# RG-LRU layer: evacuating the output-gate projection one block ahead into a separate raw tile before the GELU

A Trainium2 kernel in raw Bass, reviewed for correctness before it was run.

## The reference

~~~python
import jax
import jax.numpy as jnp
from jax import lax
import numpy as np
D_MODEL = 1024
BATCH = 1
SEQ = 128
DEPTH = 2
DEC_BATCH = 1
DEC_SEQ = 1024
PAST_LEN = 128
GRID_W = 64
N_EVEN = (DEPTH + 1) // 2
N_ODD = DEPTH // 2
EPS = 1e-6
RET_HEADS = 4
RET_DK = 128
RET_DV = 128
RET_CHUNK = 128
ROPE_BASE = 10000.0
GMLP_GROUPS = 4
GMLP_CH = 128
GMLP_CHUNK = 128
AB_SPLITS = (RET_HEADS * RET_DK, RET_HEADS * RET_DK, RET_HEADS * RET_DV, RET_HEADS * RET_DV, GMLP_GROUPS * GMLP_CH, GMLP_GROUPS * GMLP_CH)
AB_IN = sum(AB_SPLITS)
AB_OUT = RET_HEADS * RET_DV + GMLP_GROUPS * GMLP_CH
D_RNN = D_MODEL
LRU_BLOCKS = 8
LRU_BS = D_RNN // LRU_BLOCKS
LRU_C = 8.0
CONV_W = 4
CONV_PAD_L = 2
CONV_PAD_R = 1
D_FF = 4 * D_MODEL
kernel_name = 'hybrid_retention_gmlp_rglru_dit_step'
def rmsnorm(x, g):
    xf = x.astype(jnp.float32)
    y = xf * lax.rsqrt(jnp.mean(xf * xf, axis=-1, keepdims=True) + EPS)
    return (y * g.astype(jnp.float32)).astype(x.dtype)
def to_heads(t, n_heads):
    b, l, _ = t.shape
    return t.reshape(b, l, n_heads, -1).transpose(0, 2, 1, 3)
def axial_rope(t):
    length = t.shape[2]
    pos = jnp.arange(length)
    row = (pos // GRID_W).astype(jnp.float32)
    col = (pos % GRID_W).astype(jnp.float32)
    half = t.shape[-1] // 2
    nf = half // 2
    inv_freq = ROPE_BASE ** (-jnp.arange(nf, dtype=jnp.float32) / nf)
    def rot(xa, p):
        ang = p[:, None] * inv_freq[None, :]
        cos, sin = jnp.cos(ang), jnp.sin(ang)
        x1, x2 = xa[..., :nf], xa[..., nf:]
        return jnp.concatenate([x1 * cos - x2 * sin, x1 * sin + x2 * cos], axis=-1)
    tf = t.astype(jnp.float32)
    return jnp.concatenate([rot(tf[..., :half], row), rot(tf[..., half:], col)], axis=-1)
def retention_dir(q, k, v, log_gamma, s0, exclusive):
    b, h, l, dk = q.shape
    dv = v.shape[-1]
    c = RET_CHUNK
    nc = l // c
    qc = q.reshape(b, h, nc, c, dk)
    kc = k.reshape(b, h, nc, c, dk)
    vc = v.reshape(b, h, nc, c, dv)
    i = jnp.arange(c, dtype=jnp.float32)
    off = 1.0 if exclusive else 0.0
    expo = i[:, None] - i[None, :] - off
    lg = log_gamma[:, None, None]
    intra_decay = jnp.where(expo >= 0.0, jnp.exp(lg * jnp.maximum(expo, 0.0)), 0.0)
    scores = jnp.einsum('bhncd,bhnjd->bhncj', qc, kc) * intra_decay[None, :, None]
    o = jnp.einsum('bhncj,bhnje->bhnce', scores, vc)
    k_decay = jnp.exp(log_gamma[:, None] * (c - 1.0 - i)[None, :])
    chunk_kv = jnp.einsum('bhnjd,bhnje->nbhde', kc * k_decay[None, :, None, :, None], vc)
    g_chunk = jnp.exp(log_gamma * c)[None, :, None, None]
    def step(s, kv):
        return g_chunk * s + kv, s
    s_final, s_prev = lax.scan(step, s0, chunk_kv)
    q_decay = jnp.exp(log_gamma[:, None] * (i + 1.0 - off)[None, :])
    o = o + jnp.einsum('bhncd,nbhde->bhnce', qc * q_decay[None, :, None, :, None], s_prev)
    return o.reshape(b, h, l, dv), s_final
def retention_bidir(q, k, v, gate, lg_f, lg_b, s0_f, s0_b):
    o_f, s_f = retention_dir(q, k, v, lg_f, s0_f, False)
    o_b, s_b = retention_dir(jnp.flip(q, 2), jnp.flip(k, 2), jnp.flip(v, 2), lg_b, s0_b, True)
    o = o_f + jnp.flip(o_b, 2)
    mu = jnp.mean(o, axis=-1, keepdims=True)
    var = jnp.mean(jnp.square(o - mu), axis=-1, keepdims=True)
    o = (o - mu) * lax.rsqrt(var + EPS)
    b, h, l, dv = o.shape
    o = o.transpose(0, 2, 1, 3).reshape(b, l, h * dv)
    return jax.nn.silu(gate.astype(jnp.float32)) * o, s_f, s_b
def chunk_gmlp(u, v, ws, bs):
    b, l, _ = u.shape
    nc = l // GMLP_CHUNK
    u = jax.nn.gelu(u.astype(jnp.float32))
    vf = jax.nn.gelu(v.astype(jnp.float32)).reshape(b, nc, GMLP_CHUNK, GMLP_GROUPS, GMLP_CH)
    vf = vf * lax.rsqrt(jnp.mean(vf * vf, axis=-1, keepdims=True) + EPS)
    s = jnp.einsum('gpq,bnqgc->bnpgc', ws.astype(jnp.float32), vf) + bs.astype(jnp.float32).T[None, None, :, :, None]
    return u * s.reshape(b, l, GMLP_GROUPS * GMLP_CH)
def centred_dwconv(x, w, bias):
    l = x.shape[1]
    xp = jnp.pad(x, ((0, 0), (CONV_PAD_L, CONV_PAD_R), (0, 0)))
    out = bias
    for j in range(CONV_W):
        out = out + xp[:, j:j + l, :] * w[j]
    return out
def block_diag_linear(x, w, bias):
    b, l, _ = x.shape
    y = jnp.einsum('blnc,ncd->blnd', x.reshape(b, l, LRU_BLOCKS, LRU_BS), w)
    return y.reshape(b, l, D_RNN) + bias
def linear_scan(a, bx, h0):
    def combine(e1, e2):
        a1, b1 = e1
        a2, b2 = e2
        return a1 * a2, a2 * b1 + b2
    a_cum, b_cum = lax.associative_scan(combine, (a, bx), axis=1)
    h = a_cum * h0[:, None, :] + b_cum
    return h, h[:, -1, :]
def rg_lru_dir(xc, wa, ba, wx, bx, lam, h0):
    r = jax.nn.sigmoid(block_diag_linear(xc, wa, ba))
    ig = jax.nn.sigmoid(block_diag_linear(xc, wx, bx))
    log_a = -LRU_C * r * jax.nn.softplus(-lam)
    a = jnp.exp(log_a)
    mult = jnp.sqrt(-jnp.expm1(2.0 * log_a))
    return linear_scan(a, mult * (ig * xc), h0)
def setup_inputs(seed: int = 0) -> dict:
    key = jax.random.key(seed)
    keys = list(jax.random.split(key, 40))
    def nrm(shape, scale):
        return scale * jax.random.normal(keys.pop(), shape, jnp.float32)
    f32 = jnp.float32
    ret_base = jnp.asarray(np.log(2.0 ** (5 + np.arange(RET_HEADS)) - 1.0), f32)
    a0 = jax.random.uniform(keys.pop(), (N_ODD, 2, D_RNN), f32, 0.9, 0.999)
    s0 = a0 ** (1.0 / LRU_C)
    return {
        'x_prompt': nrm((BATCH, SEQ, D_MODEL), 1.0),
        'x_sample': nrm((DEC_BATCH, DEC_SEQ, D_MODEL), 1.0),
        'c': nrm((DEC_BATCH, D_MODEL), 1.0),
        'c_ctx': nrm((D_MODEL,), 1.0),
        'state_ret_fwd': nrm((DEC_BATCH, N_EVEN, RET_HEADS, RET_DK, RET_DV), 0.3),
        'state_ret_bwd': nrm((DEC_BATCH, N_EVEN, RET_HEADS, RET_DK, RET_DV), 0.3),
        'state_lru_fwd': nrm((DEC_BATCH, N_ODD, D_RNN), 0.5),
        'state_lru_bwd': nrm((DEC_BATCH, N_ODD, D_RNN), 0.5),
        'mod_w': nrm((DEPTH, D_MODEL, 6 * D_MODEL), D_MODEL ** -0.5),
        'mod_b': nrm((DEPTH, 6 * D_MODEL), 0.01),
        'norm_mix': 1.0 + nrm((DEPTH, D_MODEL), 0.02),
        'norm_mlp': 1.0 + nrm((DEPTH, D_MODEL), 0.02),
        'mlp_w1': nrm((DEPTH, D_MODEL, D_FF), D_MODEL ** -0.5),
        'mlp_w2': nrm((DEPTH, D_FF, D_MODEL), D_FF ** -0.5),
        'ab_w_in': nrm((N_EVEN, D_MODEL, AB_IN), D_MODEL ** -0.5),
        'ab_w_out': nrm((N_EVEN, AB_OUT, D_MODEL), AB_OUT ** -0.5),
        'ret_decay_fwd': ret_base[None, :] + nrm((N_EVEN, RET_HEADS), 0.05),
        'ret_decay_bwd': ret_base[None, :] + nrm((N_EVEN, RET_HEADS), 0.05),
        'gmlp_ws': nrm((N_EVEN, GMLP_GROUPS, GMLP_CHUNK, GMLP_CHUNK), GMLP_CHUNK ** -0.5),
        'gmlp_bs': 1.0 + nrm((N_EVEN, GMLP_GROUPS, GMLP_CHUNK), 0.1),
        'lru_w_in': nrm((N_ODD, D_MODEL, 2 * D_RNN), D_MODEL ** -0.5),
        'lru_conv_w': nrm((N_ODD, CONV_W, D_RNN), CONV_W ** -0.5),
        'lru_conv_b': nrm((N_ODD, D_RNN), 0.01),
        'lru_gate_a_w': nrm((N_ODD, 2, LRU_BLOCKS, LRU_BS, LRU_BS), LRU_BS ** -0.5),
        'lru_gate_a_b': nrm((N_ODD, 2, D_RNN), 0.01),
        'lru_gate_x_w': nrm((N_ODD, 2, LRU_BLOCKS, LRU_BS, LRU_BS), LRU_BS ** -0.5),
        'lru_gate_x_b': nrm((N_ODD, 2, D_RNN), 0.01),
        'lru_lambda': jnp.log(s0) - jnp.log1p(-s0),
        'lru_w_out': nrm((N_ODD, D_RNN, D_MODEL), D_RNN ** -0.5),
        'final_norm': 1.0 + nrm((D_MODEL,), 0.02),
    }
def reference(x_prompt, x_sample, c, c_ctx, state_ret_fwd, state_ret_bwd, state_lru_fwd, state_lru_bwd,
              mod_w, mod_b, norm_mix, norm_mlp, mlp_w1, mlp_w2,
              ab_w_in, ab_w_out, ret_decay_fwd, ret_decay_bwd, gmlp_ws, gmlp_bs,
              lru_w_in, lru_conv_w, lru_conv_b, lru_gate_a_w, lru_gate_a_b, lru_gate_x_w, lru_gate_x_b,
              lru_lambda, lru_w_out, final_norm):
    f32 = jnp.float32
    ab_cuts = np.cumsum(AB_SPLITS)[:-1].tolist()
    def trunk(x, cond, ret_f0, ret_b0, lru_f0, lru_b0, latent):
        ret_f, ret_b, lru_f, lru_b = [], [], [], []
        for l in range(DEPTH):
            mod = (jax.nn.silu(cond.astype(f32)) @ mod_w[l].astype(f32) + mod_b[l].astype(f32))[:, None, :]
            sh1, sc1, g1, sh2, sc2, g2 = jnp.split(mod, 6, axis=-1)
            h = rmsnorm(x, norm_mix[l]).astype(f32) * (1.0 + sc1) + sh1
            if l % 2 == 0:
                e = l // 2
                q, k, v, g, u, vv = jnp.split(h @ ab_w_in[e].astype(f32), ab_cuts, axis=-1)
                q = to_heads(q, RET_HEADS)
                k = to_heads(k, RET_HEADS) * (RET_DK ** -0.5)
                v = to_heads(v, RET_HEADS)
                if latent:
                    q, k = axial_rope(q), axial_rope(k)
                o_ret, s_f, s_b = retention_bidir(
                    q, k, v, g,
                    jax.nn.log_sigmoid(ret_decay_fwd[e].astype(f32)),
                    jax.nn.log_sigmoid(ret_decay_bwd[e].astype(f32)),
                    ret_f0[:, e].astype(f32), ret_b0[:, e].astype(f32))
                o_gm = chunk_gmlp(u, vv, gmlp_ws[e], gmlp_bs[e])
                mix = jnp.concatenate([o_ret, o_gm], axis=-1) @ ab_w_out[e].astype(f32)
                ret_f.append(s_f)
                ret_b.append(s_b)
            else:
                o = l // 2
                gate_in, x_in = jnp.split(h @ lru_w_in[o].astype(f32), 2, axis=-1)
                xc = centred_dwconv(x_in, lru_conv_w[o].astype(f32), lru_conv_b[o].astype(f32))
                h_f, s_f = rg_lru_dir(xc, lru_gate_a_w[o, 0].astype(f32), lru_gate_a_b[o, 0].astype(f32),
                                      lru_gate_x_w[o, 0].astype(f32), lru_gate_x_b[o, 0].astype(f32),
                                      lru_lambda[o, 0].astype(f32), lru_f0[:, o].astype(f32))
                h_b, s_b = rg_lru_dir(jnp.flip(xc, 1), lru_gate_a_w[o, 1].astype(f32), lru_gate_a_b[o, 1].astype(f32),
                                      lru_gate_x_w[o, 1].astype(f32), lru_gate_x_b[o, 1].astype(f32),
                                      lru_lambda[o, 1].astype(f32), lru_b0[:, o].astype(f32))
                mix = (jax.nn.gelu(gate_in) * (h_f + jnp.flip(h_b, 1))) @ lru_w_out[o].astype(f32)
                lru_f.append(s_f)
                lru_b.append(s_b)
            x = x + (g1 * mix).astype(x.dtype)
            h = rmsnorm(x, norm_mlp[l]).astype(f32) * (1.0 + sc2) + sh2
            ff = jnp.square(jax.nn.relu(h @ mlp_w1[l].astype(f32))) @ mlp_w2[l].astype(f32)
            x = x + (g2 * ff).astype(x.dtype)
        y = rmsnorm(x, final_norm)
        return y, jnp.stack(ret_f, axis=1), jnp.stack(ret_b, axis=1), jnp.stack(lru_f, axis=1), jnp.stack(lru_b, axis=1)
    bp = x_prompt.shape[0]
    zero_ret = jnp.zeros((bp, N_EVEN, RET_HEADS, RET_DK, RET_DV), f32)
    zero_lru = jnp.zeros((bp, N_ODD, D_RNN), f32)
    y_prompt, new_ret_fwd, new_ret_bwd, new_lru_fwd, new_lru_bwd = trunk(
        x_prompt, c_ctx[None, :], zero_ret, zero_ret, zero_lru, zero_lru, False)
    y_sample = trunk(x_sample, c, state_ret_fwd, state_ret_bwd, state_lru_fwd, state_lru_bwd, True)[0]
    return (y_prompt, y_sample, new_ret_fwd, new_ret_bwd, new_lru_fwd, new_lru_bwd)
_drawn_inputs = setup_inputs
def setup_inputs(seed=0):
    import zlib
    import numpy as np
    out = dict(_drawn_inputs(seed))
    spreads = {}
    factors = {'state_ret_fwd': 17.697,
     'state_ret_bwd': 16.827,
     'state_lru_fwd': 10.744,
     'state_lru_bwd': 11.884,
     'norm_mlp': 3.297,
     'lru_conv_b': 3.758,
     'lru_gate_a_b': 41.792,
     'lru_gate_x_b': 26.639,
     'final_norm': 23.162,
     'norm_mix': 3.048}
    for name, (base, spread) in spreads.items():
        noise = np.random.default_rng([zlib.crc32(name.encode()), seed]).standard_normal(out[name].shape)
        drawn = base * np.exp(spread * noise) if base else spread * noise
        out[name] = jnp.asarray(drawn.astype(out[name].dtype))
    for name, factor in factors.items():
        out[name] = (out[name] * factor).astype(out[name].dtype)
    return out
~~~

## The kernel before

This version passed the check below.

Parts that the change does not touch are left out, as marked.

~~~python
from contextlib import ExitStack
import numpy as np
import concourse.bass as bass
from concourse import mybir
F32 = mybir.dt.float32
F32R = mybir.dt.float32r
ALU = mybir.AluOpType
ACT = mybir.ActivationFunctionType
ds = bass.ds
P = 128
D_MODEL = 1024
LAT = 1024
CTX = 128
TOK = LAT + CTX
BANKS = 3
CH = TOK // BANKS
NCH = TOK // P
LCH = LAT // P
KT = D_MODEL // P
D_FF = 4 * D_MODEL
HEADS = 4
HD = HEADS * P
LRU_C = 8.0
EPS = 1e-6
GRID_W = 64
ROPE_BASE = 10000.0
GRP = 4
GROUPS = D_FF // P // GRP
MODS = 6 * KT
SH1, SC1, G1, SH2, SC2, G2 = (n * KT for n in range(6))
SECTIONS = (1, 2, 0, 3, 5, 4)
R_MODB, R_NMIX, R_NMLP = 0, 96, 112
R_CONVW, R_CONVB, R_GA, R_GX, R_LAM, R_LF, R_LB, R_FN, R_C = (
    128 + n for n in (0, 32, 40, 56, 72, 88, 96, 104, 112))
C_ID, C_DF, C_DB, C_MF, C_MB, C_QF, C_QB, C_KF, C_KB = 0, 128, 256, 384, 512, 640, 768, 896, 897
C_ALL = 898
HEAD_UNITS, HEAD_ITEMS, HEAD_MINIS, HEAD_MODS = 6, 16, 10, 8
COLS = TOK + 2
BLK_UNITS, BLK_ITEMS, BLK_MINIS = 2, 6, 4
GRP_UNITS, GRP_ITEMS, GRP_MINIS, GRP_MODS = 8, 12, 4, 6
START_ITEMS = 10
FIRST_MODS = 2 * KT
# ... lines 43 to 47 left out
AT_MIX = [Place(0, START_ITEMS, START_ITEMS), None]
AT_OUT = [AT_MIX[0].after(HEADS * HEAD_UNITS, HEADS * HEAD_ITEMS, HEADS * HEAD_MINIS), None]
AT_MLP = [AT_OUT[0].after(KT, KT, 0), None]
# ... lines 51 to 53 left out
AT_END = AT_MLP[1].after(GROUPS * GRP_UNITS, GROUPS * GRP_ITEMS, GROUPS * GRP_MINIS)
UNITS = AT_END.units
H_NORM = (0, 2 * KT, 3 * KT, 5 * KT)
H_MIX = (KT, 4 * KT)
MIX_ORDER = ((0, 1, 2, 4, 5, 6, 3, 7), tuple(range(KT)))
LATE = (2, 1)
# ... lines 60 to 70 left out
def build(nc, a):
    with ExitStack() as ctx:
# ... lines 73 to 81 left out
        TB = 4 * TOK
# ... lines 83 to 95 left out
        mod_raw = sb("mod_raw", [2, KT // 2, P])
        mod_sum = sb("mod_sum", [2, 2, P])
        t_at = [region(TB) for _ in range(10)]
        tables_at = region(4 * 2 * LAT)
        def tile_at(n, name, dtype=F32):
            return sb(name, [TOK], t_at[n], dtype)
        turned = tile_at(0, "turned")
        swapped = tile_at(1, "swapped")
        kT = tile_at(2, "kT")
        v_raw = tile_at(3, "v_raw")
        k_fwd = tile_at(4, "k_fwd")
        k_bwd = tile_at(5, "k_bwd")
        qT = tile_at(6, "qT")
        v_row = tile_at(7, "v_row")
        probs = tile_at(8, "probs")
        s_bwd = tile_at(9, "s_bwd")
        rope = sb("rope", [2, LAT], tables_at)
        sumsq = sb("sumsq", [TOK])
        rstd = sumsq
        square_start = sb("square_start", [TOK], t_at[8] + 32)
        square_out = sb("square_out", [TOK], tables_at)
        square_mlp = tile_at(8, "square_mlp")
        gained_start = [sb(f"gained_start_{n}", [COLS], t_at[m]) for n, m in enumerate((3, 7))]
        gained_out = [sb(f"gained_out_{k}", [COLS], t_at[0] + k * 4640) for k in range(KT)]
        gained_mlp = sb("gained_mlp", [COLS], tables_at)
        hid_hi = sb("hid_hi", [GRP, TOK], t_at[0], F32R)
        hid_lo = sb("hid_lo", [GRP, TOK], t_at[4], F32R)
        relu = sb("relu", [TOK], tables_at)
        relu2 = tile_at(9, "relu2")
        xc = tile_at(0, "xc")
        rate = [tile_at(1, "rate_f"), tile_at(3, "rate_b")]
        gated = [tile_at(2, "gated_f"), tile_at(4, "gated_b")]
        gelu_gate = tile_at(5, "gelu_gate")
        work = [tile_at(6, "work_f"), tile_at(7, "work_b")]
        LPAD, RPAD = 2, 1
        CTX0 = LPAD + LAT + RPAD
        xin = sb("xin", [CTX0 + LPAD + CTX + RPAD], tables_at)
        gate_w = sb("gate_w", [4, P], tables_at + 4 * 1160)
        par_rows = sb("par_rows", [2, P], t_at[0])
        ws_rows = sb("ws_rows", [HEADS, P], t_at[1])
        consts = sb("consts", [C_ALL], t_at[2])
        dec_row = sb("dec_row", [2 * HEADS], t_at[3])
        bs_row = sb("bs_row", [HEADS * P], t_at[4])
        exps = sb("exps", [2, HEADS, P], t_at[5])
        sp_z, sp_neg, sp_max, sp_exp, sp_r, sp_r2, sp_q = (
            sb(name, [24], t_at[6] + 128 * n) for n, name in enumerate(
                ("sp_z", "sp_neg", "sp_max", "sp_exp", "sp_r", "sp_r2", "sp_q")))
        ident = sb("ident", [P])
        ones = sb("ones", [P])
        mask = sb("mask", [HEADS, P])
        q_rows = sb("q_rows", [2, P])
        q_dec = sb("q_dec", [2, P])
        bs_all = sb("bs_all", [HEADS, P])
        wsT = sb("wsT", [HEADS, P])
        par = sb("par", [2 * P])
        cond = sb("cond", [2, KT])
        mod = sb("mod", [2, MODS, 2])
        gain = sb("gain", [KT, 2])
        k_dec = sb("k_dec", [2, HEADS])
        g_chunk = sb("g_chunk", [2, HEADS])
        lg = sb("lg", [2 * HEADS])
        lru_rate = sb("lru_rate", [2 * KT])
        lru_fall = sb("lru_fall", [2 * KT])
        eps = sb("eps", [1])
        s0_fwd = sb("s0_fwd", [P], t_at[1] + 4 * LAT)
        bias = sb("bias", [8, 2])
        stats = sb("stats", [NCH, 6])
# ... lines 163 to 168 left out
        psum = ctx.enter_context(nc.psum_tensor("psum", [P, 2, BANKS, 512], F32))
        mod_psum = ctx.enter_context(nc.psum_tensor("mod_psum", [P, 512], F32))
        ssq_psum = ctx.enter_context(nc.psum_tensor("ssq_psum", [P, 512], F32))
        x_spill = nc.dram_tensor("x_spill", (P, KT * TOK), F32, kind="Internal").ap()
        def sem(name):
            return ctx.enter_context(nc.semaphore(name))
# ... lines 175 to 252 left out
        def at(i, per, c):
            return c if i is None else i * per + c
        def tokens(t):
            return ((t[:, 0:LAT], 0), (t[:, LAT:TOK], 1))
        LATC = LAT // CH
        LREST = LAT - LATC * CH
# ... lines 259 to 290 left out
        N_PAR = len(par_loads)
        block = ctx.enter_context(nc.Block())
        @block.sync
        def _(sp):
            sp.nop().then_inc(state_out, 32)
            for n in range(NCH):
                src = a["x_sample"][0, n * P:(n + 1) * P, :] if n < LCH else a["x_prompt"][0]
                sp.dma_start(x_rows[:, n, :], src).then_inc(x_landed, 16)
            def load_unit(i, per, c, src):
                sp.wait_ge(split_done, at(i, per, c + 1))
                sp.sem_inc(passed, 1)
                dst = w_raw[:, c % 2, :].rearrange("p (k m) -> p k m", k=src.shape[1])
                sp.dma_start(dst, src).then_inc(raw_landed[c % 2], 16)
            def load_mod(i, per, c, layer):
                src = cols(a["mod_w"][layer], at(i, per, c - layer * MODS) * P)
                for half in range(2):
                    sp.wait_ge(mod_summed, at(i, 2 * per, 2 * (c - FIRST_MODS) + half + 1))
                    sp.sem_inc(passed, 1)
                    sp.dma_start(mod_raw[:, half], src[:, half * KT // 2:(half + 1) * KT // 2, :]).then_inc(mod_landed[half], 16)
            def cols(w, start):
                w = w[:, start:start + P] if isinstance(start, int) else w[:, ds(sp.snap(start), P)]
# ... lines 312 to 342 left out
            def head(h):
                for j, section in enumerate(SECTIONS):
                    load_unit(h, HEAD_UNITS, j, cols(a["ab_w_in"][0], h * P + section * HD))
                    if j == 2:
                        sp.wait_ge(unit_done, h * HEAD_UNITS + 1)
                        sp.dma_start(s0_fwd[:], a["state_ret_fwd"][0, 0, ds(h, 1)].rearrange("a d e -> (a d) e")).then_inc(state_in, 16)
                        sp.dma_start(chunk(s_bwd, LCH - 1), a["state_ret_bwd"][0, 0, ds(h, 1)].rearrange("a d e -> (a d) e")).then_inc(state_in, 16)
# ... lines 350 to 361 left out
            with sp.Fori(0, KT) as b:
# ... lines 363 to 365 left out
                for d in range(2):
                    for j, name in enumerate(("lru_gate_a_w", "lru_gate_x_w")):
                        src = a[name][0, d, ds(b, 1)].rearrange("a c d -> (a c) d")
                        sp.dma_start(gate_w[:, 2 * d + j, :], src).then_inc(gate_landed, 16)
            out_proj(1, a["lru_w_out"][0])
            mlp(1)
            sp.wait_ge(lru_done, 1 + KT)
            sp.dma_start(a["new_lru_fwd"][0, 0].rearrange("(b p) -> p b", p=P), lru_last[:, 0, :]).then_inc(stored, 16)
            sp.dma_start(a["new_lru_bwd"][0, 0].rearrange("(b p) -> p b", p=P), lru_last[:, 1, :]).then_inc(stored, 16)
            for n in range(NCH):
                item_out(sp, None, 0, AT_END.items + n)
                dst = a["y_sample"][0, n * P:(n + 1) * P, :] if n < LCH else a["y_prompt"][0]
                sp.dma_start(dst, y_rows[:, n, :]).then_inc(stored, 16)
            sp.wait_ge(stored, 16 * (NCH + 2))
            sp.wait_ge(state_out, 32 + 32 * HEADS)
            sp.wait_ge(x_spilled, 32)
        @block.gpsimd
        def _(pool):
# ... lines 384 to 386 left out
            def split(i, s):
                pool.wait_ge(raw_landed[s], at(i, 16, 16))
                if i is not None:
                    pool.wait_ge(unit_done, i * 2 + (s - 1))
                pool.sem_inc(passed, 1)
                pool.tensor_copy(w_hi[:, s, :], w_raw[:, s, :]).then_inc(hi_done, 1)
# ... lines 393 to 422 left out
        def _(pe):
# ... lines 424 to 502 left out
            def head(h):
# ... lines 504 to 508 left out
                def mod_col(c):
                    if c == 0:
                        pe.wait_ge(mod_read, h + 1)
                    mod_column(h, HEAD_MODS, M0 + c)
                big(0, 0).then_inc(unit_done, 1)
                big(1, 1).then_inc(unit_done, 1)
                mod_col(0)
                s = mini(2)
                pe.wait_ge(k_ready, h + 1)
                turn(s, kT).then_inc(mini_done, 1)
                big(3, 2).then_inc(unit_done, 1)
                mod_col(1)
                s = mini(4)
                pe.wait_ge(activated, at(h, HEAD_UNITS, 2))
                turn(s, v_raw).then_inc(mini_done, 1)
                mod_col(2)
                big(5, 3).then_inc(unit_done, 1)
                mod_col(3)
                s = mini(6)
# ... lines 528 to 538 left out
                last.then_inc(mini_done, 1)
                big(9, 4).then_inc(unit_done, 1)
                mod_col(4)
                s = mini(10)
# ... lines 543 to 556 left out
                turn(s, kT).then_inc(mini_done, 1)
                big(13, 5).then_inc(unit_done, 1)
                mod_col(6)
                s = mini(14)
# ... lines 561 to 568 left out
            def out_proj(l):
                order, late = MIX_ORDER[l], LATE[l]
                I, U = AT_OUT[l].items, AT_OUT[l].units
                spans = ((order[:KT - late], True), (order[KT - late:], False))
                for tiles, early in spans:
                    for c in range(2):
# ... lines 575 to 582 left out
                        if not early:
                            mm.then_inc(unit_done, 1)
                for c in range(2, KT):
                    project(None, 0, I + c, 0, U + c, width=TOK).then_inc(unit_done, 1)
            def mlp(l):
                I, U = AT_MLP[l].items, AT_MLP[l].units
                def group(g):
# ... lines 590 to 594 left out
                    for j in range(GRP):
                        waits = norm_waits(2 * l + 1) if isinstance(g, int) and g == 0 and j == 0 else (None, None)
                        project(g, GRP_ITEMS, I + j, GRP_UNITS, U + j, *waits).then_inc(unit_done, 1)
                        if j:
                            mod_col(j - 1)
# ... lines 600 to 610 left out
                    for half in range(2):
                        second(U + GRP, half, (GRP - 1,), first=False).then_inc(unit_done if half else mini_done, 1)
                    mod_col(3)
                    for j in range(1, GRP):
                        unit = U + GRP + j
                        for half in range(2):
                            take_set(g, GRP_ITEMS, I + GRP + 2 * j + half)
                            if half == 0:
                                pe.wait_ge(split_done, at(g, GRP_UNITS, unit + 3))
                            second(unit, half, range(GRP)).then_inc(unit_done if half else mini_done, 1)
                        if j > 1:
                            mod_col(2 + j)
# ... lines 623 to 631 left out
            def lru_block(b):
                waits = norm_waits(2) if isinstance(b, int) else (None, None)
                project(b, BLK_ITEMS, I1, BLK_UNITS, U1, *waits).then_inc(unit_done, 1)
                project(b, BLK_ITEMS, I1 + 1, BLK_UNITS, U1 + 1).then_inc(unit_done, 1)
                for j in range(4):
                    s = take_set(b, BLK_ITEMS, I1 + 2 + j)
# ... lines 638 to 660 left out
        def _(act):
            steps = Steps()
            for dst, src in par_loads:
                act.dma_start(dst, src).then_inc(par_landed, 16)
            item_out(act, None, 0, 0)
            act.activation(cond[:].rearrange("p c k -> p (c k)"), par[:, R_C:R_C + 2 * KT], ACT.Silu).then_inc(cond_ready, 1)
# ... lines 667 to 681 left out
            def square_tile(n, k):
                if k >= 2:
                    act.wait_ge(sq_added, n * (KT - 1) + k - 1)
                dst = sumsq if k == 0 else square(n)
                act.activation(dst[:], x[:, k, :], ACT.Square).then_inc(sq_ready, 1)
            def gain_tile(n, k):
                m = gained(n, k)
# ... lines 689 to 701 left out
            def roots(n):
                for c in range(BANKS):
                    act.wait_ge(ssq_done, BANKS * n + c + 1)
                    act.activation(rstd[:, c * CH:(c + 1) * CH], ssq_psum[:, 0:CH], ACT.Sqrt, bias=eps[:],
                                   scale=1.0 / D_MODEL).then_inc(ssq_read, 1)
            def biased(t, b, func, scale=1.0):
                for v, c in tokens(t):
                    last = act.activation(v, v, func, bias=bias[:, b, c:c + 1], scale=scale)
                return last
            def out_proj(l):
                act.wait_ge(unit_done, AT_OUT[l].units)
                for n, k in enumerate(MIX_ORDER[l]):
                    if l == 1 and n < KT - 1:
# ... lines 715 to 719 left out
                    if l == 1:
                        act.wait_ge(lru_done, 1 + KT)
                    act.activation(h_hi[:, k, 0:TOK], mix[:, k, :], ACT.Copy).then_inc(part_hi, 1)
                norm = 2 * l + 1
                for k in range(KT - 1):
                    item_out(act, None, 0, AT_OUT[l].items + k)
                    gain_tile(norm, k)
                    square_tile(norm, k)
                act.wait_ge(unit_done, AT_MLP[l].units)
                for k in range(KT):
                    if k == 2:
# ... lines 731 to 735 left out
            def mlp(l):
                I, U, M = AT_MLP[l].items, AT_MLP[l].units, AT_MLP[l].minis
                def group(g):
                    for j in range(GRP):
                        chunks = BANKS * (l * GRP * GROUPS + j)
                        for c in range(BANKS):
                            t = slice(c * CH, (c + 1) * CH)
                            if c < BANKS - 1:
                                act.wait_ge(scaled, at(g, 2 * GRP, 2 * (l * GRP * GROUPS + j) + c + 1))
                                act.activation(relu[:, t], relu[:, t], ACT.Relu, bias=bias[:, j, 0:1]).then_inc(relu_ready, 1)
                            else:
                                item_out(act, g, GRP_ITEMS, I + j)
                                act.activation(relu[:, c * CH:LAT], relu[:, c * CH:LAT], ACT.Relu, bias=bias[:, j, 0:1])
                                act.activation(relu[:, LAT:TOK], relu[:, LAT:TOK], ACT.Relu, bias=bias[:, j, 1:2]).then_inc(relu_ready, 1)
                        for c in range(BANKS):
                            t = slice(c * CH, (c + 1) * CH)
# ... lines 752 to 781 left out
            with act.Fori(0, HEADS) as h:
# ... lines 783 to 790 left out
                item_out(act, h, HEAD_ITEMS, I0)
                biased(turned, 0, ACT.Identity, float(P) ** -0.5).then_inc(activated, 1)
                act.wait_ge(activated, at(h, HEAD_UNITS, 1))
                swap().then_inc(projected, 1)
                item_out(act, h, HEAD_ITEMS, I0 + 1)
                biased(v_raw, 1, ACT.Identity).then_inc(activated, 1)
                item_out(act, h, HEAD_ITEMS, I0 + 3)
                biased(turned, 2, ACT.Identity).then_inc(activated, 1)
                act.wait_ge(activated, at(h, HEAD_UNITS, 3))
                swap().then_inc(projected, 1)
# ... lines 801 to 805 left out
                item_out(act, h, HEAD_ITEMS, I0 + 5)
                biased(v_raw, 3, ACT.Silu).then_inc(activated, 1)
                item_out(act, h, HEAD_ITEMS, I0 + 9)
                biased(kT, 4, ACT.Gelu_apprx_tanh).then_inc(activated, 1)
                mini(5)
                s = (I0 + 10) % 2
                act.activation(by_bank(qT[:]), whole(s), ACT.Copy).then_inc(read_out[s], 1)
                act.wait_ge(o_var, h + 1)
                act.activation(row_rstd[:], mean_var[:, :, 1], ACT.Sqrt, bias=eps[:]).then_inc(o_root, 1)
                mini(7)
                s = (I0 + 12) % 2
# ... lines 817 to 821 left out
                act.wait_ge(act_step, summed)
                act.activation(vf_rstd[:], vf_sum[:], ACT.Sqrt, bias=eps[:], scale=1.0 / P).then_inc(vf_root, 1)
                item_out(act, h, HEAD_ITEMS, I0 + 13)
                biased(k_fwd, 5, ACT.Gelu_apprx_tanh).then_inc(activated, 1)
                mini(8)
                act.wait_ge(x_spilled, 16)
                s = (I0 + 14) % 2
                act.activation(by_bank(tile_of(mix, h)), whole(s), ACT.Copy).then_inc(read_out[s], 1)
            steps.leave(HEADS)
            out_proj(0)
            mlp(0)
            spill(2)
            I0, U0, M0 = AT_MIX[1].items, AT_MIX[1].units, AT_MIX[1].minis
            def conv_bias(i, n):
                item_out(act, i, BLK_ITEMS, I0 + n * BLK_ITEMS)
                for c, (start, size) in enumerate(((LPAD, LAT), (CTX0 + LPAD, CTX))):
                    t = xin[:, start:start + size]
                    last = act.activation(t, t, ACT.Identity, bias=bias[:, 0, c:c + 1])
                last.then_inc(xin_ready, 1)
            def lru_block(b, last_block):
                for j in range(4):
                    d, kind = j // 2, j % 2
                    s = (I0 + 2 + j) % 2
                    if kind == 0:
                        act.wait_ge(scanned, at(b, 2, d + 1))
                    act.wait_ge(mini_done, at(b, BLK_MINIS, M0 + j + 1))
                    act.activation(by_bank((gated if kind else rate)[d][:]), whole(s), ACT.Sigmoid,
                                   bias=col(par, b + ((R_GX if kind else R_GA) + d * KT))).then_inc(read_out[s], 1)
                act.wait_ge(lru_done, b + 1)
                for d in range(2):
                    item_out(act, b, BLK_ITEMS, I0 + 2 + 2 * d)
                    act.activation(work[d][:], rate[d][:], ACT.Exp, scale=col(lru_fall, b + d * KT)).then_inc(act_exp, 1)
                    act.activation(rate[d][:], rate[d][:], ACT.Tanh, scale=col(lru_rate, b + d * KT)).then_inc(tanh_ready, 1)
                for d in range(2):
                    act.wait_ge(under_root, at(b, 2, d + 1))
                    act.activation(work[d][:], work[d][:], ACT.Sqrt, scale=-1.0).then_inc(root_ready, 1)
                if not last_block:
                    conv_bias(b, 1)
                item_out(act, b, BLK_ITEMS, I0 + 1)
                biased(gelu_gate, 1, ACT.Gelu_apprx_tanh).then_inc(gelu_ready, 1)
            conv_bias(None, 0)
            with act.Fori(0, KT - 1) as b:
                lru_block(b, False)
            lru_block(KT - 1, True)
            out_proj(1)
            mlp(1)
            act.wait_ge(ssq_done, BANKS * 4 + 1)
            act.activation(y_rstd[:], ssq_psum[:, 0:NCH], ACT.Sqrt, bias=eps[:], scale=1.0 / D_MODEL).then_inc(ssq_read, 1)
            act.wait_ge(y_rstd_ready, 1)
            for n in range(0, NCH, 2):
                s = (AT_END.items + n) % 2
                act.wait_ge(mini_done, AT_END.minis + n + 1)
                act.activation(y_rows[:, n, :].rearrange("p (k t) -> p k t", k=KT),
                               psum[:, s, 0:2, :].rearrange("p b (k t) -> p (b k) t", k=4), ACT.Copy,
                               scale=y_rstd[:, n:n + 1]).then_inc(read_out[s], 1)
        @block.vector
        def _(dve):
            steps = Steps()
            def after(value):
                dve.wait_ge(dve_step, value)
            for start_at_one in (relu2_ready, hid_ready, gm_out, lru_done):
                dve.nop().then_inc(start_at_one, 1)
            dve.nop().then_inc(mod_summed, 2)
            dve.nop().then_inc(scanned, 2)
            dve.wait_ge(mini_done, 1)
            dve.tensor_copy(par[:], psum[:, 0, 0, 0:2 * P])
            dve.tensor_copy(wsT[:].rearrange("p (b g) t -> p b (g t)", b=2), psum[:, 0, 1:3, 0:2 * P])
            dve.tensor_copy(bs_all[:].rearrange("p (b g) t -> p b (g t)", b=2), psum[:, 0, 1:3, 2 * P:4 * P])
            dve.tensor_copy(sp_z[:, 2 * HEADS:24], psum[:, 0, 0, R_LAM:R_LAM + 2 * KT])
            dve.tensor_copy(sp_z[:, 0:2 * HEADS], psum[:, 0, 0, 2 * P:2 * P + 2 * HEADS]).then_inc(read_out[0], 1)
            dve.tensor_copy(ident[:], consts[:, C_ID:C_ID + P])
            dve.tensor_copy(q_rows[:].rearrange("p d t -> p (d t)"), consts[:, C_QF:C_QF + 2 * P])
            item_out(dve, None, 0, 0)
# ... lines 895 to 980 left out
            def reciprocals(n):
# ... lines 982 to 985 left out
                dve.wait_ge(rstd_ready, BANKS * (n + 1))
            def scale_out(s, b, dst, factor=None):
                shifts = psum[:, s, BANKS - 1, CH:CH + 2]
                if factor is None:
# ... lines 990 to 998 left out
            def out_proj(l):
# ... lines 1000 to 1006 left out
                for k in range(KT):
                    s = (AT_OUT[l].items + k) % 2
                    if k in (0, 3):
                        dve.wait_ge(x_back[k // 3], 16 * (l + 1))
                    dve.wait_ge(unit_done, AT_OUT[l].units + k + 1)
                    update(s, k, l, G1).then_inc(read_out[s], 1)
                    if k == 0:
# ... lines 1014 to 1020 left out
            def mlp(l):
                I, U, M = AT_MLP[l].items, AT_MLP[l].units, AT_MLP[l].minis
                norm = 2 * l + 2
                def group(g, last):
                    if l == 0:
                        steps.enter(None if last else g, 14 * GRP_MODS)
                    for j in range(GRP):
                        tile = l * GRP * GROUPS + j
                        chunks = BANKS * tile
                        s = (I + j) % 2
                        dve.wait_ge(unit_done, at(g, GRP_UNITS, U + j + 1))
                        dve.wait_ge(hid_ready, at(g, BANKS * GRP, chunks + 1))
                        dve.tensor_copy(bias[:, j, :], psum[:, s, BANKS - 1, CH:CH + 2])
# ... lines 1034 to 1048 left out
                    for k in range(2 * GRP):
# ... lines 1050 to 1052 left out
                        else:
                            dve.wait_ge(unit_done, at(g, GRP_UNITS, U + GRP + k // 2 + 1))
                        update(s, k, l, G2).then_inc(read_out[s], 1)
                        if l == 0 and k in (1, 3):
# ... lines 1057 to 1086 left out
            with dve.Fori(0, HEADS) as h:
                steps.enter(h, 41 + 14 * HEAD_MODS)
                def unit(n):
                    dve.wait_ge(unit_done, at(h, HEAD_UNITS, U0 + n + 1))
                def mini(n):
                    dve.wait_ge(mini_done, at(h, HEAD_MINIS, M0 + n + 1))
                def mod_sum_(n):
                    sum_mod(h, HEAD_MODS, FIRST_MODS + n)
                def rotate(dst):
                    dve.tensor_tensor(dst[:, 0:LAT], turned[:, 0:LAT], rope[:, 0, :], ALU.mult).then_inc(dve_step, 1)
                    steps.done()
                    dve.tensor_tensor(swapped[:, 0:LAT], swapped[:, 0:LAT], rope[:, 1, :], ALU.mult).then_inc(dve_step, 1)
                    after(steps.done())
                    dve.tensor_tensor(dst[:, 0:LAT], dst[:, 0:LAT], swapped[:, 0:LAT], ALU.add).then_inc(dve_step, 1)
                    steps.done()
                    return dve.tensor_copy(dst[:, LAT:TOK], turned[:, LAT:TOK])
# ... lines 1103 to 1109 left out
                s = I0 % 2
                scale_out(s, 0, turned, float(P) ** -0.5).then_inc(read_out[s], 1)
                mod_sum_(0)
                dve.wait_ge(projected, h * 2 + 1)
                rotate(kT).then_inc(k_ready, 1)
                unit(1)
                s = (I0 + 1) % 2
                scale_out(s, 1, v_raw).then_inc(read_out[s], 1)
                mini(0)
                s = (I0 + 2) % 2
# ... lines 1120 to 1127 left out
                s = (I0 + 3) % 2
                scale_out(s, 2, turned).then_inc(read_out[s], 1)
                mod_sum_(3)
                dve.wait_ge(projected, h * 2 + 2)
# ... lines 1132 to 1139 left out
                s = (I0 + 5) % 2
                scale_out(s, 3, v_raw).then_inc(read_out[s], 1)
                mini(2)
                dve.wait_ge(state_in, h * 32 + 32)
# ... lines 1144 to 1170 left out
                s = (I0 + 9) % 2
                scale_out(s, 4, kT).then_inc(read_out[s], 1)
                mod_sum_(5)
                mini(6)
# ... lines 1175 to 1203 left out
                s = (I0 + 13) % 2
                scale_out(s, 5, k_fwd).then_inc(read_out[s], 1)
                mod_sum_(7)
                mini(9)
# ... lines 1208 to 1217 left out
            I0, U0 = AT_MIX[1].items, AT_MIX[1].units
            dve.memset(xin[:, 0:LPAD], 0.0)
            dve.memset(xin[:, LPAD + LAT:CTX0 + LPAD], 0.0)
            dve.memset(xin[:, CTX0 + LPAD + CTX:], 0.0).then_inc(xc_ready, 1)
            runs = ((0, LAT, 0), (LAT, TOK, CTX0))
            def convolution(i, n):
                b = n if i is None else i + n
                dve.wait_ge(unit_done, at(i, BLK_UNITS, U0 + n * BLK_UNITS + 1))
                dve.wait_ge(xc_ready, b + 1)
                s = I0 % 2
                dve.tensor_copy(bias[:, 0, :], psum[:, s, BANKS - 1, CH:CH + 2])
                dve.tensor_tensor(xin[:, LPAD:LPAD + LATC * CH].rearrange("p (c t) -> p c t", c=LATC), psum[:, s, 0:LATC, 0:CH],
                                  rstd[:, 0:LATC * CH].rearrange("p (c t) -> p c t", c=LATC), ALU.mult)
                dve.tensor_tensor(xin[:, LPAD + LATC * CH:LPAD + LAT], psum[:, s, LATC, 0:LREST], rstd[:, LATC * CH:LAT], ALU.mult)
                dve.tensor_tensor(xin[:, CTX0 + LPAD:CTX0 + LPAD + CTX], psum[:, s, LATC, LREST:CH], rstd[:, LAT:TOK],
                                  ALU.mult).then_inc(read_out[s], 1)
                dve.wait_ge(xin_ready, b + 1)
                if n:
                    dve.wait_ge(gated_ready, at(i, 2, 2 * n))
                for j in range(4):
                    for start, end, row in runs:
                        src, w = xin[:, row + j:row + j + end - start], col(par, b + (R_CONVW + j * KT))
                        if j == 0:
                            last = dve.tensor_scalar(xc[:, start:end], src, w, col(par, b + R_CONVB), ALU.mult, ALU.add)
                        else:
                            last = dve.scalar_tensor_tensor(out=xc[:, start:end], in0=src, scalar=w, in1=xc[:, start:end],
                                                            op0=ALU.mult, op1=ALU.add)
                        if j < 3:
                            last.then_inc(dve_step, 1)
                            done = steps.done()
                    if j < 3:
                        after(done)
                last.then_inc(xc_ready, 1)
            def lru_block(b, last_block):
                steps.enter(None if last_block else b, 10 if last_block else 16)
                dve.wait_ge(unit_done, at(b, BLK_UNITS, U0 + 2))
                dve.wait_ge(lru_done, b + 1)
                s = (I0 + 1) % 2
                scale_out(s, 1, gelu_gate).then_inc(read_out[s], 1)
                if last_block:
                    for k in range(KT - 1):
                        dve.tensor_copy(h_hi[:, k, 0:TOK], mix[:, k, :]).then_inc(part_hi, 1)
                for d in range(2):
                    dve.wait_ge(tanh_ready, at(b, 2, d + 1))
                    dve.scalar_tensor_tensor(out=work[d][:], in0=work[d][:], scalar=1.0, in1=rate[d][:],
                                             op0=ALU.add, op1=ALU.mult).then_inc(dve_step, 1)
                    after(steps.done())
                    dve.tensor_scalar(rate[d][:], work[d][:], -1.0, 1.0, ALU.mult, ALU.add).then_inc(dve_step, 1)
                    after(steps.done())
                    dve.scalar_tensor_tensor(out=work[d][:], in0=work[d][:], scalar=2.0, in1=work[d][:],
                                             op0=ALU.subtract, op1=ALU.mult).then_inc(under_root, 1)
                if not last_block:
                    convolution(b, 1)
                for d in range(2):
                    dve.wait_ge(root_ready, at(b, 2, d + 1))
                    dve.wait_ge(gated_ready, at(b, 2, d + 1))
                    dve.tensor_tensor(gated[d][:], work[d][:], gated[d][:], ALU.mult).then_inc(dve_step, 1)
                    after(steps.done())
                    for start, end, _row in runs:
                        step = 1 if d == 0 else -1
                        first = col(par, b + (R_LF, R_LB)[d]) if start == 0 else 0.0
                        last = dve.tensor_tensor_scan(work[d][:, start:end][:, ::step], rate[d][:, start:end][:, ::step],
                                                      gated[d][:, start:end][:, ::step], first, ALU.mult, ALU.add)
                        if start == 0:
                            last.then_inc(dve_step, 1)
                            steps.done()
                    last.then_inc(scanned, 1)
                dve.wait_ge(scanned, at(b, 2, 4))
                dve.tensor_copy(col(lru_last[:, 0, :], b), work[0][:, TOK - 1:TOK])
                dve.tensor_copy(col(lru_last[:, 1, :], b), work[1][:, LAT:LAT + 1]).then_inc(dve_step, 1)
                after(steps.done())
                dve.tensor_tensor(work[1][:], work[1][:], work[0][:], ALU.add).then_inc(dve_step, 1)
                after(steps.done())
                dve.wait_ge(gelu_ready, b + 1)
                dve.tensor_tensor(tile_of(mix, b), work[1][:], gelu_gate[:], ALU.mult).then_inc(lru_done, 1)
                steps.leave(1 if last_block else KT - 1)
            convolution(None, 0)
            dve.wait_ge(x_spilled, 32)
            with dve.Fori(0, KT - 1) as b:
                lru_block(b, False)
            lru_block(KT - 1, True)
            out_proj(1)
            mlp(1)
            dve.wait_ge(ssq_read, BANKS * 4 + 1)
            dve.reciprocal(y_rstd[:], y_rstd[:]).then_inc(y_rstd_ready, 1)
            dve.wait_ge(y_rstd_ready, 1)
            for n in range(1, NCH, 2):
                s = (AT_END.items + n) % 2
                dve.wait_ge(mini_done, AT_END.minis + n + 1)
                dve.tensor_scalar(y_rows[:, n, :].rearrange("p (k t) -> p k t", k=KT),
                                  psum[:, s, 0:2, :].rearrange("p b (k t) -> p (b k) t", k=4), y_rstd[:, n:n + 1], None,
                                  ALU.mult).then_inc(read_out[s], 1)
def constants():
    i = np.arange(P, dtype=np.float64)
    ahead = i[None, :] - i[:, None]
    table = np.zeros((P, C_ALL), np.float32)
    for at, block in ((C_ID, np.eye(P)), (C_DF, np.maximum(ahead, 0)), (C_DB, np.maximum(-ahead - 1, 0)),
                      (C_MF, ahead >= 0), (C_MB, ahead < 0),
                      (C_QF, np.broadcast_to(i + 1, (P, P))), (C_QB, np.broadcast_to(P - 1 - i, (P, P)))):
        table[:, at:at + P] = block
    table[:, C_KF], table[:, C_KB] = P - 1 - i, i
    pos = np.arange(LAT)
    half = P // 2
    freq = (np.float32(ROPE_BASE) ** (-np.arange(half // 2, dtype=np.float32) / np.float32(half // 2))).astype(np.float32)
    turns = np.zeros((P, 2, LAT), np.float32)
    for part, p in enumerate((pos // GRID_W, pos % GRID_W)):
        angle = (p.astype(np.float32)[None, :] * freq[:, None]).astype(np.float64)
        for side, sign in enumerate((-1.0, 1.0)):
            rows = slice(part * half + side * half // 2, part * half + (side + 1) * half // 2)
            turns[rows, 0], turns[rows, 1] = np.cos(angle), sign * np.sin(angle)
    return table, turns
_INS = ['x_prompt', 'x_sample', 'c', 'c_ctx', 'state_ret_fwd', 'state_ret_bwd', 'state_lru_fwd', 'state_lru_bwd',
# ... lines 1330 to 1332 left out
_OUTS = [('y_prompt', (1, CTX, D_MODEL)), ('y_sample', (1, LAT, D_MODEL)), ('new_ret_fwd', (1, 1, HEADS, P, P)),
         ('new_ret_bwd', (1, 1, HEADS, P, P)), ('new_lru_fwd', (1, 1, D_MODEL)), ('new_lru_bwd', (1, 1, D_MODEL))]
def kernel(**inputs):
# ... lines 1336 to 1341 left out
    for name, value in named.items():
        arrays[f"in_{name}"] = value
        args[name] = nc.dram_tensor(f"in_{name}", value.shape, F32, kind="ExternalInput").ap()
    for name, shape in _OUTS:
        args[name] = nc.dram_tensor(f"out_{name}", shape, F32, kind="ExternalOutput").ap()
# ... lines 1347 to 1351 left out
~~~

## The change

The output-gate projection of each LRU block used to sit in PSUM until the Vector engine began that block, because it was scaled straight into `gelu_gate`. The change adds a staging tile, `gate_raw`, so that the Vector engine can scale the next block's gate out of PSUM in the middle of the current block, between the first gated multiply and its scan. The Scalar engine then applies bias and GELU from `gate_raw` into `gelu_gate`. This frees the PSUM set sooner for the Tensor engine's gate matmuls and uses time in which the Vector engine would wait for its own result.

~~~diff
--- before.py
+++ after.py
@@ -125,8 +125,9 @@
         xc = tile_at(0, "xc")
         rate = [tile_at(1, "rate_f"), tile_at(3, "rate_b")]
         gated = [tile_at(2, "gated_f"), tile_at(4, "gated_b")]
         gelu_gate = tile_at(5, "gelu_gate")
+        gate_raw = tile_at(8, "gate_raw")
         work = [tile_at(6, "work_f"), tile_at(7, "work_b")]
         LPAD, RPAD = 2, 1
         CTX0 = LPAD + LAT + RPAD
         xin = sb("xin", [CTX0 + LPAD + CTX + RPAD], tables_at)
@@ -857,9 +858,11 @@
                     act.activation(work[d][:], work[d][:], ACT.Sqrt, scale=-1.0).then_inc(root_ready, 1)
                 if not last_block:
                     conv_bias(b, 1)
                 item_out(act, b, BLK_ITEMS, I0 + 1)
-                biased(gelu_gate, 1, ACT.Gelu_apprx_tanh).then_inc(gelu_ready, 1)
+                for src, dst in zip(tokens(gate_raw), tokens(gelu_gate)):
+                    last = act.activation(dst[0], src[0], ACT.Gelu_apprx_tanh, bias=bias[:, 1, src[1]:src[1] + 1])
+                last.then_inc(gelu_ready, 1)
             conv_bias(None, 0)
             with act.Fori(0, KT - 1) as b:
                 lru_block(b, False)
             lru_block(KT - 1, True)
@@ -1247,14 +1250,16 @@
                             done = steps.done()
                     if j < 3:
                         after(done)
                 last.then_inc(xc_ready, 1)
+            def output_gate(i, n):
+                dve.wait_ge(unit_done, at(i, BLK_UNITS, U0 + n * BLK_UNITS + 2))
+                if n:
+                    dve.wait_ge(gelu_ready, at(i, 1, n))
+                s = (I0 + 1) % 2
+                scale_out(s, 1, gate_raw).then_inc(read_out[s], 1)
             def lru_block(b, last_block):
                 steps.enter(None if last_block else b, 10 if last_block else 16)
-                dve.wait_ge(unit_done, at(b, BLK_UNITS, U0 + 2))
-                dve.wait_ge(lru_done, b + 1)
-                s = (I0 + 1) % 2
-                scale_out(s, 1, gelu_gate).then_inc(read_out[s], 1)
                 if last_block:
                     for k in range(KT - 1):
                         dve.tensor_copy(h_hi[:, k, 0:TOK], mix[:, k, :]).then_inc(part_hi, 1)
                 for d in range(2):
@@ -1271,9 +1276,12 @@
                 for d in range(2):
                     dve.wait_ge(root_ready, at(b, 2, d + 1))
                     dve.wait_ge(gated_ready, at(b, 2, d + 1))
                     dve.tensor_tensor(gated[d][:], work[d][:], gated[d][:], ALU.mult).then_inc(dve_step, 1)
-                    after(steps.done())
+                    multiplied = steps.done()
+                    if d == 0 and not last_block:
+                        output_gate(b, 1)
+                    after(multiplied)
                     for start, end, _row in runs:
                         step = 1 if d == 0 else -1
                         first = col(par, b + (R_LF, R_LB)[d]) if start == 0 else 0.0
                         last = dve.tensor_tensor_scan(work[d][:, start:end][:, ::step], rate[d][:, start:end][:, ::step],
@@ -1291,8 +1299,9 @@
                 dve.wait_ge(gelu_ready, b + 1)
                 dve.tensor_tensor(tile_of(mix, b), work[1][:], gelu_gate[:], ALU.mult).then_inc(lru_done, 1)
                 steps.leave(1 if last_block else KT - 1)
             convolution(None, 0)
+            output_gate(None, 0)
             dve.wait_ge(x_spilled, 32)
             with dve.Fori(0, KT - 1) as b:
                 lru_block(b, False)
             lru_block(KT - 1, True)
~~~

## The check

The check is the build for the chip, then a run in the instruction-level simulator with its race detector on. The run must end, and the outputs must be finite and agree with the reference within bounds. The ways it can end:

A. it passes
B. a data race: two accesses to the same memory (SBUF, PSUM or DRAM) that nothing orders, a PSUM bank conflict among them
C. a semaphore race: a wait that different increments can meet, or an increment or clear that is not ordered with a wait and can change what the wait sees
D. deadlock or hang: instructions wait on each other for ever, whether the build finds the cycle, the simulator stops, or the run times out
E. NaN or inf turns up in an output or on the way
F. wrong values: finite, but they differ from the reference by more than the check allows
G. a read of memory that was never written or still holds another tile's data, or an access out of bounds
H. the build refuses the kernel: no space, an operand or instruction that the hardware rules do not allow, or a check of the builder such as low-precision accumulation
I. the chip stops the program with an error

## The review, before the run

**The waits that moved or vanished (highest risk).** The old `lru_block` opened on the Vector engine with `dve.wait_ge(unit_done, at(b, BLK_UNITS, U0 + 2))` and `dve.wait_ge(lru_done, b + 1)`. Both are gone from there, so everything they covered must be found again.

- `unit_done`: `output_gate(b, 1)` waits for `U0 + 2b + 4`. At b = 6 that is `U0 + 16`, the value the old block 7 waited for. The last block's writes to `h_hi` therefore still follow the Tensor engine's last projection from it.
- `lru_done` for `work` and `rate`: the Scalar engine still runs `act.wait_ge(lru_done, b + 1)` before Exp and Tanh, and the Vector engine waits on `tanh_ready`. Safe.
- `lru_done` for `gelu_gate`: the Scalar engine is now its only writer, and it writes after the same wait. Safe.
- `lru_done` for `mix`: in the last block the Vector engine first runs `dve.tensor_copy(h_hi[:, k, 0:TOK], mix[:, k, :])` for k = 0..6. Tile 6 is written by `dve.tensor_tensor(tile_of(mix, b), ...).then_inc(lru_done, 1)` at the end of trip b = 6, just before the loop ends.
  - `lru_done` starts at 1, so the old wait for 8 proved that this write had landed.
  - Now no wait stands between that multiply and the copies. `steps.enter` and `steps.leave` look like bookkeeping only: `Steps()` is given no engine.
  - Tiles 0..5 are covered. Block 6 waited on `tanh_ready`, which follows the Scalar engine's wait for `lru_done >= 7`. Tile 6 has no such path.

Program order does not close this. The Trainium skill's VectorE page says that the drain between Vector instructions does not make a same-engine read-after-write safe. The kernel follows that rule everywhere: `after(steps.done())` between dependent Vector operations, `dve.wait_ge(scanned, at(b, 2, 4))`, and `dve.wait_ge(y_rstd_ready, 1)` after the engine's own reciprocal. Six independent copies run in between, but nothing orders the write of tile 6 with its read.

**`gate_raw`.** It aliases `t_at[8]`, shared with `probs` and `square_mlp`.
- Norm 2's squares end before `ssq_done`, the Sqrt and the reciprocal, all ahead of `convolution(None, 0)`.
- `gained_out_7` ends at byte 37096 from `t_at[0]`. If the regions are contiguous, it overlaps the first 232 bytes of `t_at[8]`. In `out_proj(1)` the Scalar engine writes it after its own GELU and after `lru_done >= 1 + KT`. Safe.
- Vector write to Scalar read: `item_out(act, b, BLK_ITEMS, I0 + 1)`. Scalar read to next Vector write: `gelu_ready >= b + 1`. The same pair protects `bias[:, 1, :]`.

**Counts.** `gelu_ready` rises once per block, and both Vector waits in trip b ask for b + 1. `output_gate` runs once before the loop and 7 times in it, giving 8 evacuations for 8 blocks. `dve_step` stays at 16 per looped block and 10 in the last: 4 + 4 + 2, plus 6 for the convolution. `multiplied` is taken before `output_gate`, which adds no step.

**`read_out` order.** On the odd set, items 1, 3 and 5 alternate Vector, Scalar, Scalar. The Tensor engine refills a set only after its previous item was read, so the next block's item 1 cannot be counted before this block's item 5.

**Deadlock.** `output_gate(b, 1)` needs block b + 1's second projection and block b's GELU. The projection needs the set freed by this block's last Sigmoid. The GELU follows the square roots and `conv_bias(b, 1)`, which need only Vector work already issued. No cycle appears in the lines shown.

**Shapes and numerics.** Both `tokens()` slices match, the bias column index is 0 or 1, the arithmetic is unchanged, and `gate_raw` is fully written before it is read.

The place that deserves the least trust is the run of `mix` copies that opens the last block.

Chances: A 10, B 81, C 3, D 2, E 0.5, F 2, G 1, H 0.3, I 0.2.

Forecast: B.

## The result

The version failed with a data race.

~~~text
RaceCondition: Single-core race (core 0)
READ(mix_50) without proper synchronization with prior op WRITE(mix_50) which is DVE instruction #2458, but this READ is only synchronized with DVE instructions through #2457.
Prior Instruction I-10050 : DVE TensorTensor out=[dt.float32@mix_50_set:R[DVE_tmp_10055][[9216, 128], [1, 1152]]] in=[dt.float32@work_b_100_set:[[1152, 128], [1, 1152]], dt.float32@gelu_gate_97_set:[[1152, 128], [1, 1152]]] op=AluOpType.mult  update:S[lru_done]++1
Current Instruction I-10065 : DVE TensorCopy out=[dt.float32r@h_hi_51_set+6924:[[9232, 128], [1, 1152]]] in=[dt.float32@mix_50_set+6912:[[9216, 128], [1, 1152]]]  update:S[part_hi]++1
~~~

## The repair

A later version passed the same check. Against the failing version:

~~~diff
--- before.py
+++ after.py
@@ -1254,18 +1254,19 @@
             def output_gate(i, n):
                 dve.wait_ge(unit_done, at(i, BLK_UNITS, U0 + n * BLK_UNITS + 2))
                 if n:
                     dve.wait_ge(gelu_ready, at(i, 1, n))
                 s = (I0 + 1) % 2
                 scale_out(s, 1, gate_raw).then_inc(read_out[s], 1)
             def lru_block(b, last_block):
                 steps.enter(None if last_block else b, 10 if last_block else 16)
                 if last_block:
+                    dve.wait_ge(lru_done, KT)
                     for k in range(KT - 1):
                         dve.tensor_copy(h_hi[:, k, 0:TOK], mix[:, k, :]).then_inc(part_hi, 1)
                 for d in range(2):
                     dve.wait_ge(tanh_ready, at(b, 2, d + 1))
                     dve.scalar_tensor_tensor(out=work[d][:], in0=work[d][:], scalar=1.0, in1=rate[d][:],
                                              op0=ALU.add, op1=ALU.mult).then_inc(dve_step, 1)
                     after(steps.done())
                     dve.tensor_scalar(rate[d][:], work[d][:], -1.0, 1.0, ALU.mult, ALU.add).then_inc(dve_step, 1)
                     after(steps.done())
~~~

## Why

The change moved the scaling of the output gate from the top of `lru_block` into `output_gate` and deleted the four lines that did it there. One of them was `dve.wait_ge(lru_done, b + 1)`. Next to the scaling it looked like a guard on `gelu_gate`, which after the change only the Scalar engine writes. In the last block it also guarded the lines right below it: `for k in range(KT - 1): dve.tensor_copy(h_hi[:, k, 0:TOK], mix[:, k, :])`.

The message fits these lines by arithmetic. The read starts at `mix_50_set+6912`, and 6912 = 6 × 1152, so it is the copy with k = 6. The output offset agrees: 6924 = 6 × 1154, and 1154 is `COLS`. The write is the TensorTensor of `work_b` and `gelu_gate` that updates `lru_done`, that is `dve.tensor_tensor(tile_of(mix, b), work[1][:], gelu_gate[:], ALU.mult).then_inc(lru_done, 1)`. Tile 6 is written by the block with b = 6, the last trip of `dve.Fori(0, KT - 1)`. The copies are the first Vector work after that loop.

Before the change, block 7 waited for `lru_done` to reach 8. The semaphore starts at 1 through `start_at_one`, and blocks 0 to 6 add seven, so 8 means that the write of tile 6 has completed. After the change the last wait before the copies is older than that write. The Vector engine waits with `after(steps.done())` on the add into `work[1]`, waits for `gelu_ready`, issues the multiply and goes on. The message says the read is synchronized only through #2457 while the write is #2458. This fits the add being the last operation known to be complete.

The copies k = 0 to 5 are ordered by another path. In block 6 the Scalar engine passes `act.wait_ge(lru_done, b + 1)`, a wait for 7, before its Tanh. The Vector engine then waits on `tanh_ready`. The value 7 covers the writes of blocks 0 to 5. The matching path for tile 6 runs through block 7's `tanh_ready`, which the Vector engine awaits only after the copies.

The repair is one line, `dve.wait_ge(lru_done, KT)` inside `if last_block:`. KT is 8, the value the old wait asked for at b = 7. It makes the Vector engine hold the copies until its own multiply has signalled, which is a real ordering and not a way to quiet the checker. It cannot hang: all eight increments come from Vector instructions issued earlier in program order. The seven looped blocks get no wait back. There the first Vector work already waits on `tanh_ready`, which follows the Scalar engine's own `act.wait_ge(lru_done, b + 1)`, and the version without a wait there passed this check.

The rest of the change stays as it was in the version that passed: `gate_raw`, `output_gate` and its `gelu_ready` wait, `multiplied`, and the Scalar engine's new GELU loop. They have no part in the fault.

The evidence does not show what values the racing version would have given, since the run ended at the race.

## On a chip

Probably little harm, though nothing was run on a chip. The Trainium skill's VectorE page says that the drain does not make a same-engine read-after-write safe without a semaphore, but it also reports that, in the cases it measured, one intervening Vector operation removed the stale read. Here six copies stand between the write of tile 6 and its read, so the order would likely hold by distance alone, with no semaphore to guarantee it.

## The review in hindsight

The review named the race, the tile and the letter. The deciding step was to list what the deleted `dve.wait_ge(lru_done, b + 1)` had protected, reader by reader, and not to stop at `gelu_gate`, the buffer it stood beside. That search reached `mix` and the copies that now open the last block.

Two further steps made it firm. It counted `lru_done` from its starting value of 1, so that 8 stood for the write by b = 6. It then separated tiles 0 to 5, which reach the Vector engine through `tanh_ready`, from tile 6, which has no such path. The tool stopped on exactly that tile.

It also noted the six copies in between, and kept B over F because distance is not an order.

## What to carry to other kernels

When work moves out of a block and its wait goes with it, list every later access that the wait ordered, not only the buffer named beside it. Pay special attention to the peeled first or last trip, which may hold reads that the looped trips do not. On the Vector engine, program order does not count as an order: a read of the engine's own earlier write needs a wait for a semaphore value that includes that write, or an explicit drain. Count that value from the semaphore's starting value.
